# Six-block trunk of feed-forward, gated linear attention and spatial gating layers

A Trainium2 kernel in raw Bass, and a series of changes to it. Each change is traced through the code, then its result is given.

The kernel transposes 128-row token tiles into a feature-major stream x and runs the six blocks of PLAN over it: four feed-forward blocks, one gated linear attention block and one spatial gating block. The sync engine loads weight chunks into two slots of raw. The scalar engine rounds each chunk into whi or next_hi, the vector engine takes the remainder into wlo or next_lo, and the tensor engine adds up three matmul terms per tile in PSUM banks. The vector and scalar engines empty those banks, and the pool engine shares the norm arithmetic and some of the loads. Explicit semaphores order everything: landed, w_hi, w_lo and w_used count chunks, tile_out counts emptied tiles, and const_in and small_in count loads of small constants.

## The inputs

The reference program's inputs, by name, type and shape:

~~~text
x_prompt: float32 [1, 256, 1024]
x_sample: float32 [8, 16, 1024]
state_gla: float32 [1, 8, 4, 128, 256]
norm_pre: float32 [2, 3, 1024]
norm_post: float32 [2, 3, 1024]
ffn_w_gate: float32 [2, 2, 1024, 4096]
ffn_w_up: float32 [2, 2, 1024, 4096]
ffn_w_down: float32 [2, 2, 4096, 1024]
gla_w_in: float32 [1, 1024, 3088]
gla_w_gate2: float32 [1, 16, 512]
gla_b_gate: float32 [1, 512]
gla_norm: float32 [1, 256]
gla_w_out: float32 [1, 1024, 1024]
sgu_w_in: float32 [1, 1024, 6144]
sgu_b_in: float32 [1, 6144]
sgu_ln_g: float32 [1, 3072]
sgu_ln_b: float32 [1, 3072]
sgu_w_s: float32 [1, 4, 128, 128]
sgu_b_s: float32 [1, 4, 128]
sgu_w_out: float32 [1, 3072, 1024]
~~~

## The kernel

This version passes the check below. Parts that the changes do not touch are left out, as marked.

~~~python
from contextlib import ExitStack
import concourse.bass as bass
from concourse import mybir
F32 = mybir.dt.float32
F32R = mybir.dt.float32r
U32 = mybir.dt.uint32
ALU = mybir.AluOpType
ACT = mybir.ActivationFunctionType
P = 128
WIDE = 256
KT = 8
BANK = 512
RMS_EPS = 1e-6
def build_trunk(nc, a, outs, plan):
    seq, D = a["x_prompt"].shape[1:]
    dec_batch, dec_seq = a["x_sample"].shape[:2]
    NP = seq // P
    NT = NP + 1
    TOK = NT * P
    DK = D // P
    FF = a["ffn_w_gate"].shape[-1]
    FK = FF // P
    assert dec_batch * dec_seq == P and DK == KT and TOK <= BANK
    FFN_CHUNKS = 2 * FF // WIDE + FF // (P * KT) * (D // WIDE)
    DOWN_STEPS = FK // KT
    QUARTERS = D // WIDE
    HEADS, DH, DV = a["state_gla"].shape[2:]
    VT = DV // P
    RANK = a["gla_w_gate2"].shape[1]
    GLA_TAU = 16.0
    GCH = 64
    assert DH == P and DV == WIDE and HEADS * DV == D and dec_seq <= GCH
    Q_CHUNKS = HEADS * DH // WIDE
    V_TILE = 4 * Q_CHUNKS
    R_TILE = V_TILE + HEADS * NT
    R_AT = 2 * Q_CHUNKS + HEADS
    OUT_AT = R_AT + HEADS
    DEC_BANKS = (3, 7, 2, 3)
    GLA_CHUNKS = OUT_AT + QUARTERS
    HALF = a["sgu_ln_g"].shape[1]
    SPATIAL = a["sgu_w_s"].shape[1]
    LN_EPS = 1e-5
    V_CHUNKS = HALF // WIDE
    SGU_STEPS = HALF // (P * KT)
    SGU_CHUNKS = 2 * V_CHUNKS + SGU_STEPS * QUARTERS
    U_TILE = NT * V_CHUNKS
    SGU_OUT_TILE = U_TILE + HALF // P
    PER_SET = KT * P // WIDE
# ... lines 49 to 58 left out
    CHUNKS = chunk0[-1]
# ... lines 60 to 63 left out
    with ExitStack() as ctx:
        def sb(name, shape, dt=F32):
            return ctx.enter_context(nc.sbuf_tensor(name + "_sb", shape, dt))
        def shared(*wanted):
            with ExitStack() as scope:
                return [scope.enter_context(nc.sbuf_tensor(name + "_sb", shape, dt))
                        for name, shape, dt in wanted]
        def sem(name):
            return ctx.enter_context(nc.semaphore(name))
# ... lines 73 to 131 left out
        NEXT = 2
        y_rows, = shared(("y_rows", [P, NT, D], F32))
        x_rows = yg[:, :, :].rearrange("p k t -> p (k t)").rearrange("p (n d) -> p n d", n=NT)
        banks = [ctx.enter_context(nc.psum_tensor(f"bank{i}", [P, BANK], F32)) for i in range(8)]
        proj = banks[:4]
        NPROJ = len(proj)
        free_banks = banks[2:]
        stat = banks[4]
        const_in = sem("const_in")
        small_in = sem("small_in")
        x_in = [sem(f"x_in{i}") for i in range(2)]
        landed = [sem(f"landed{i}") for i in range(2)]
        w_hi = sem("w_hi")
        w_lo = sem("w_lo")
        w_used = sem("w_used")
        y_first = sem("y_first")
        tile_out = sem("tile_out")
        consts_ready = sem("consts_ready")
        xt_ready = sem("xt_ready")
# ... lines 151 to 234 left out
        def v_at(i, t):
            at = i % PER_SET * WIDE
            return v_set[i // PER_SET][:, t, at:at + WIDE]
        def gain(g, b, k):
            kind, layer, which = plan[b]
            return g[:, bass.ds((layer * 3 + which) * DK + k, 1)]
# ... lines 241 to 248 left out
        @block.sync
        def _(sp):
            def by_k(w):
                return w.rearrange("(k p) c -> p k c", p=P)
            sp.dma_start(raw[:, 0], by_k(a["ffn_w_gate"][0, 0])[:, :, 0:WIDE]).then_inc(landed[0], 16)
            sp.dma_start(ident_tri[:, :, :], a["ident_tri"]).then_inc(const_in, 16)
            for i, half in enumerate((slice(0, D // 2), slice(D // 2, D))):
                sp.dma_start(x_rows[:, 0:NP, half], xp[:, :, half]).then_inc(x_in[i], 16)
                sp.dma_start(x_rows[:, NP, half], xs[:, half]).then_inc(x_in[i], 16)
                if i == 0:
                    sp.dma_start(g_pre[:, :], a["gain_pre"]).then_inc(const_in, 16)
            def load(n, src, slot, first=False):
                if not first:
                    sp.wait_ge(w_lo, n - 1)
                sp.dma_start(raw[:, slot], src).then_inc(landed[slot], 16)
            for b, (kind, layer, which) in enumerate(plan):
                n0 = chunk0[b]
                if kind == "ffn":
                    i = which // 2
                    gate, up = by_k(a["ffn_w_gate"][layer, i]), by_k(a["ffn_w_up"][layer, i])
                    down = by_k(a["ffn_w_down"][layer, i])
                    if b > 0:
                        load(n0, gate[:, :, 0:WIDE], 0)
                    load(n0 + 1, up[:, :, 0:WIDE], 1, b == 0)
                    if b == 0:
                        sp.dma_start(g_post[:, :], a["gain_post"]).then_inc(small_in, 16)
                        sp.dma_start(g_head[:, :], a["gain_head"]).then_inc(small_in, 16)
                        sp.dma_start(u_bias[:, :], a["u_bias"]).then_inc(small_in, 16)
                        sp.dma_start(pair_mask[:, :], a["pair_mask"]).then_inc(small_in, 16)
                    with sp.Fori(1, FF // WIDE) as it:
                        load(n0 + 2 * it, gate[:, :, bass.ds(it * WIDE, WIDE)], 0)
                        load(n0 + 2 * it + 1, up[:, :, bass.ds(it * WIDE, WIDE)], 1)
                    with sp.Fori(0, QUARTERS) as q:
                        for step in range(DOWN_STEPS):
                            load(n0 + 2 * FF // WIDE + DOWN_STEPS * q + step,
                                 down[:, KT * step:KT * step + KT, bass.ds(q * WIDE, WIDE)], step % 2)
                if kind == "gla":
                    w_in, w_out = by_k(a["gla_w_in"][layer // 2]), by_k(a["gla_w_out"][layer // 2])
# ... lines 287 to 304 left out
            for half in range(2):
                for t in range(NT):
                    g = half * NT + t
                    sp.wait_ge(yt_out, g + 1)
                    dst = (yp[:, t, :] if t < NP else ys)[:, half * BANK:(half + 1) * BANK]
                    sp.dma_start(dst, y_rows[:, t, half * BANK:(half + 1) * BANK]).then_inc(stored, 16)
            sp.wait_ge(stored, 16 * 2 * NT)
        @block.scalar
        def _(act):
            def round_chunk(n, slot, first=False):
                act.wait_ge(landed[slot], 8 * (n - slot) + 16)
                if not first:
                    act.wait_ge(w_used, n - 1)
                act.activation(whi[:, slot], raw[:, slot], ACT.Copy).then_inc(w_hi, 1)
            def round_next(n):
                act.wait_ge(landed[1], 8 * (n - 1) + 16)
                act.activation(next_hi[:, :, :], raw[:, 1], ACT.Copy).then_inc(w_hi, 1)
            def hi_x(b, k):
                act.wait_ge(x_new, DK * b + k + 1)
                act.activation(xhi[:, k, :], x[:, k, :], ACT.Copy, scale=gain(g_pre, b, k)).then_inc(x_hi, 1)
            def square_x(k):
                act.activation(yg[:, k, :], x[:, k, :], ACT.Square).then_inc(x_sq, 1)
            def pre_factor(b):
                act.wait_ge(factor_ready, stat0[b] + 1)
                act.activation(r_pre[:, :], stat[:, 0:TOK], ACT.Copy).then_inc(pre_read, 1)
            def output(b, n1, steps, started=False):
                def group(q, parity):
                    for step in range(steps):
                        n = n1 + q * steps + step
                        if n + 1 >= CHUNKS or started and n == n1:
                            continue
                        round_chunk(n + 1, (steps * parity + step + 1) % 2)
                        if n + 1 == chunk0[b + 1]:
                            round_next(n + 2)
                    for j in range(2):
                        m = 2 * q + j
                        if j == 0:
                            act.wait_ge(y_first, QUARTERS * b + q + 1)
                        else:
                            act.wait_ge(w_used, n1 + (q + 1) * steps)
                        act.wait_ge(y_acc, DK * b + max(m, 1))
                        psum = proj[2 * parity + j][:, 0:TOK]
                        act.activation(sq[:, j, :], psum, ACT.Square).then_inc(y_sq, 1)
                        act.activation(yg[:, bass.ds(m, 1), :], psum, ACT.Copy,
                                       scale=gain(g_post, b, m)).then_inc(tile_out, 1)
                for q in range(QUARTERS):
                    group(q, q % 2)
                act.wait_ge(factor_ready, stat0[b + 1])
                act.wait_ge(y_scaled, 2 * b + 1)
                act.activation(acc[:, :], stat[:, 0:TOK], ACT.Copy).then_inc(post_read, 1)
            round_chunk(0, 0, True)
            act.wait_ge(const_in, 32)
            for k in range(DK):
                hi_x(0, k)
                if k == 5:
                    round_next(1)
            act.wait_ge(small_in, 64)
            act.wait_ge(xt_ready, DK)
            for k in range(DK):
                square_x(k)
            for b, (kind, layer, which) in enumerate(plan):
                n0 = chunk0[b]
                if b > 0:
                    for k in range(DK):
                        hi_x(b, k)
                        square_x(k)
                if kind == "ffn":
                    f0 = ff0[b]
                    def silu(it):
                        for j in range(2):
                            act.wait_ge(tile_out, tile0[b] + 4 * it + j + 1)
                            act.activation(h_gate[:, j, :], h_gate[:, j, :], ACT.Silu).then_inc(silu_ready, 1)
                    def round_h(it):
                        for j in range(2):
                            act.wait_ge(prod_ready, f0 + 2 * it + j + 1)
                            act.activation(hhi[:, bass.ds(2 * it + j, 1), :], h_up[:, j:j + 1, :], ACT.Copy)\
                               .then_inc(h_hi, 1)
# ... lines 382 to 391 left out
                if kind == "gla":
                    def tile_cols(buf, t):
                        return buf[:, :, t * P:(t + 1) * P]
# ... lines 395 to 406 left out
                    for t in range(NT):
                        act.wait_ge(g_abs, t + 1)
                        act.activation(log_g_rows[:, t, :], log_g_rows[:, t, :], ACT.Exp, scale=-1.0)\
                           .then_inc(g_exp, 1)
                    for t in range(NT):
                        act.wait_ge(g_exp, t + 1)
                        act.activation(log_g_rows[:, t, :], log_g_rows[:, t, :], ACT.Ln, bias=ones[:, 0:1])\
                           .then_inc(g_log, 1)
                    round_chunk(n0 + 5, 1)
                    round_chunk(n0 + 6, 0)
                    for t in range(NT):
                        act.wait_ge(b_copied, t + 1)
                        act.activation(tile_cols(e_pos, t), tile_cols(b_cum, t), ACT.Exp, scale=1 / GLA_TAU)\
                           .then_inc(b_exp, 1)
                        act.activation(tile_cols(e_neg, t), tile_cols(b_cum, t), ACT.Exp, scale=-1 / GLA_TAU)\
                           .then_inc(b_exp, 1)
                    act.wait_ge(b_diff, 2)
                    act.activation(k_dec[:, :, :], k_dec[:, :, :], ACT.Exp, scale=1 / GLA_TAU).then_inc(d_exp, 1)
                    round_chunk(n0 + 7, 1)
                    round_chunk(n0 + 8, 0)
                    def round_o(h):
                        for i in range(VT):
                            act.wait_ge(o_gated, VT * h + i + 1)
                            act.activation(ohi[:, VT * h + i, :], ot[:, i, :], ACT.Copy).then_inc(o_hi, 1)
                    for h in range(HEADS):
                        act.wait_ge(k_turned, h + 1)
                        act.activation(k_rows[:, :], banks[3][:, 0:TOK], ACT.Copy).then_inc(k_out, 1)
                        round_chunk(n0 + R_AT + h + 1, (h + 1) % 2)
# ... lines 435 to 442 left out
                        for i in range(VT):
                            act.activation(ot[:, i, :], banks[5 + i][:, 0:TOK], ACT.Copy,
                                           scale=g_head[:, i:i + 1]).then_inc(o_out, 1)
                        for i in range(VT):
                            act.wait_ge(tile_out, tile0[b] + R_TILE + VT * h + i + 1)
                            act.activation(r_silu[:, VT * h + i, :], r_silu[:, VT * h + i, :], ACT.Silu)\
                               .then_inc(r_silu_done, 1)
# ... lines 450 to 452 left out
                if kind == "sgu":
                    def v_gelu(i):
                        for t in range(NT):
                            act.wait_ge(tile_out, tile0[b] + NT * i + t + 1)
                            act.activation(v_at(i, t), v_at(i, t), ACT.Gelu).then_inc(v_act, 1)
                    def round_u(i):
                        for j in range(2):
                            c = 2 * i + j
                            act.wait_ge(u_prod, c + 1)
                            act.activation(uhi[c // KT][:, c % KT, :], u_tile[:, j, :], ACT.Copy).then_inc(u_hi, 1)
# ... lines 463 to 469 left out
                    for i in range(V_CHUNKS):
# ... lines 471 to 473 left out
                        for j in range(2):
                            c = 2 * i + j
                            act.wait_ge(tile_out, tile0[b] + U_TILE + c + 1)
                            act.activation(u_tile[:, j, :], u_tile[:, j, :], ACT.Gelu, bias=u_bias[:, c:c + 1])\
                               .then_inc(u_act, 1)
# ... lines 479 to 486 left out
        def _(dve):
            def split_chunk(n, slot):
                dve.wait_ge(w_hi, n + 1)
                dve.tensor_tensor(wlo[:, slot], raw[:, slot], whi[:, slot].bitcast(F32), ALU.subtract)\
                   .then_inc(w_lo, 1)
            def lo_x(b, k):
                dve.wait_ge(x_hi, DK * b + k + 1)
                dve.scalar_tensor_tensor(xlo[:, k, :], x[:, k, :], gain(g_pre, b, k), xhi[:, k, :].bitcast(F32),
                                         ALU.mult, ALU.subtract).then_inc(x_lo, 1)
            def split_next(n):
                dve.wait_ge(w_hi, n + 1)
                dve.tensor_tensor(next_lo[:, :, :], raw[:, 1], next_hi[:, :, :].bitcast(F32), ALU.subtract)\
                   .then_inc(w_lo, 1)
            def mean(s, features, scale=1.0):
                dve.wait_ge(sums_ready, s + 1)
                dve.tensor_scalar(mean_sq[:, :], stat[:, TOK:TOK + NT], 1 / (features * scale ** 2),
                                  RMS_EPS / scale ** 2, ALU.mult, ALU.add).then_inc(mean_ready, 1)
            def spread(s, buf):
                dve.wait_ge(rstd_ready, s + 1)
                dve.tensor_tensor(diag[:, :].rearrange("p (t f) -> p t f", t=NT),
                                  ident_tri[:, 0:1, :].to_broadcast([P, NT, P]),
                                  rstd[:, buf, :].to_broadcast([P, NT, P]), ALU.mult).then_inc(diag_ready, 1)
# ... lines 509 to 516 left out
            def output(b, n1, steps, started=False):
                if b > 0:
                    dve.wait_ge(y_scaled_pool, (DK - 2) * b)
                dve.memset(acc[:, :], 0.0).then_inc(y_acc, 1)
                for q in range(QUARTERS):
                    for step in range(steps):
                        n = n1 + q * steps + step
                        if n + 1 >= CHUNKS or started and n == n1:
                            continue
                        split_chunk(n + 1, (n + 1) % 2)
                        if n + 1 == chunk0[b + 1]:
                            split_next(n + 2)
                    for j in range(2):
                        m = 2 * q + j
                        if m == DK - 1:
                            continue
                        dve.wait_ge(y_sq, DK * b + m + 1)
                        dve.wait_ge(y_acc, DK * b + 1 + m)
                        dve.tensor_tensor(acc[:, :], acc[:, :], sq[:, j, :], ALU.add).then_inc(y_acc, 1)
            dve.memset(ones[:, :], 1.0).then_inc(consts_ready, 1)
            split_chunk(0, 0)
            dve.wait_ge(const_in, 32)
            for k in range(DK):
                dve.wait_ge(xt_ready, k + 1)
                dve.tensor_copy(x[:, k, :], free_banks[k % len(free_banks)][:, 0:TOK]).then_inc(x_new, 1)
                if k > 0:
                    lo_x(0, k - 1)
            lo_x(0, DK - 1)
            split_next(1)
            for b, (kind, layer, which) in enumerate(plan):
                n0, T0, last = chunk0[b], tile0[b], b == len(plan) - 1
                if kind == "ffn":
                    f0 = ff0[b]
                    def gate(it, first):
                        dve.wait_ge(w_used, n0 + 2 * it + 1)
                        for j in range(2):
                            if not first:
                                dve.wait_ge(prod_ready, f0 + 2 * it + j - 1)
                            dve.tensor_tensor(h_gate[:, j, :], proj[j][:, 0:TOK], r_pre[:, :], ALU.mult)\
                               .then_inc(tile_out, 1)
                    def product(it, first):
                        T, f = T0 + 4 * it + 2, f0 + 2 * it
                        dve.wait_ge(w_used, n0 + 2 * it + 2)
                        for j in range(2):
                            if not first:
                                dve.wait_ge(h_lo, f + j - 1)
                            dve.tensor_tensor(h_up[:, j, :], proj[2 + j][:, 0:TOK], r_pre[:, :], ALU.mult)\
                               .then_inc(tile_out, 1)
                        for j in range(2):
                            dve.wait_ge(tile_out, T + j + 1)
                            dve.wait_ge(silu_ready, f + j + 1)
                            dve.tensor_tensor(h_up[:, j, :], h_up[:, j, :], h_gate[:, j, :], ALU.mult)\
                               .then_inc(prod_ready, 1)
# ... lines 570 to 578 left out
                    split_chunk(n0 + 4, 0)
                    with dve.Fori(2, FF // WIDE) as it:
                        product(it - 1, False)
                        split_chunk(n0 + 2 * it + 1, 1)
                        gate(it, False)
                        split_chunk(n0 + 2 * it + 2, 0)
                    product(FF // WIDE - 1, False)
                    output(b, n0 + 2 * FF // WIDE, DOWN_STEPS)
                if kind == "gla":
                    dve.wait_ge(small_in, 64)
                    dve.memset(scores[:, :], 0.0).then_inc(scores_out, 1)
                    dve.wait_ge(wz_split, 1)
                    dve.tensor_tensor(wz_lo[:, :, :], wz[:, :, :], wz_hi[:, :, :].bitcast(F32), ALU.subtract)\
                       .then_inc(wz_split, 1)
                    pre_acc(b)
                    mean(stat0[b], D)
                    spread(stat0[b], 0)
                    dve.wait_ge(z_mm, 1)
                    for t in range(NT):
# ... lines 598 to 601 left out
                    def evac_qk(i):
                        dve.wait_ge(w_used, n0 + i + 1)
                        which_qk, at = divmod(i, Q_CHUNKS)
                        for j in range(2):
                            dve.scalar_tensor_tensor(qk[:, 2 * at + j, which_qk, :], proj[2 * (i % 2) + j][:, 0:TOK],
                                                     (DH ** -0.5, 1.0)[which_qk], r_pre[:, :], ALU.mult, ALU.mult)\
                               .then_inc(tile_out, 1)
                    def evac_v(h):
                        dve.wait_ge(w_used, n0 + 2 * Q_CHUNKS + h + 1)
                        for t in range(NT):
                            dve.tensor_scalar(v_rows[:, t, h * DV:(h + 1) * DV], proj[(NT * h + t) % NPROJ][:, 0:DV],
                                              rstd[:, 0, t:t + 1], None, ALU.mult).then_inc(tile_out, 1)
                    evac_qk(0)
                    split_chunk(n0 + 3, 1)
                    evac_qk(1)
                    split_chunk(n0 + 4, 0)
                    evac_qk(2)
                    for t in range(NT):
                        dve.wait_ge(g_log, t + 1)
                        dve.scalar_tensor_tensor(log_g_rows[:, t, :], banks[5 + t][:, :], 0.0, log_g_rows[:, t, :],
                                                 ALU.min, ALU.subtract).then_inc(g_done, 1)
                    split_chunk(n0 + 5, 1)
                    evac_qk(3)
                    evac_v(0)
                    split_chunk(n0 + 6, 0)
                    dve.wait_ge(z_mm, 4)
                    for t in range(NT):
                        dve.tensor_copy(b_cum[:, :, t * P:(t + 1) * P],
                                        banks[5 + t][:, :].rearrange("p (h t) -> p h t", h=HEADS))\
                           .then_inc(b_copied, 1)
                    dve.wait_ge(b_copied, NT)
                    for at, size, span in ((0, seq, GCH), (seq, P, dec_seq)):
                        cut = lambda buf: buf[:, :, at:at + size].rearrange("p h (c l) -> p h c l", l=span)
                        dve.tensor_tensor(cut(k_dec), cut(b_cum)[:, :, :, span - 1:span].to_broadcast(
                                              [P, HEADS, size // span, span]), cut(b_cum), ALU.subtract)\
                           .then_inc(b_diff, 1)
                    evac_v(1)
                    dve.wait_ge(d_exp, 1)
                    for h in range(HEADS):
                        dve.tensor_tensor(k_dec[:, h, :], k_dec[:, h, :], qk[:, h, 1, :], ALU.mult)\
                           .then_inc(k_decayed, 1)
                    split_chunk(n0 + 7, 1)
                    evac_v(2)
                    dve.wait_ge(b_exp, 2 * NT)
                    for h in range(HEADS):
                        dve.tensor_tensor(qk[:, h, 0, :], qk[:, h, 0, :], e_pos[:, h, :], ALU.mult)
                        dve.tensor_tensor(qk[:, h, 1, :], qk[:, h, 1, :], e_neg[:, h, :], ALU.mult)\
                           .then_inc(qk_ready, 1)
                    split_chunk(n0 + 8, 0)
                    evac_v(3)
# ... lines 652 to 666 left out
                    for h in range(HEADS):
                        if h > 0:
                            spread(stat0[b] + h, 1)
                        dve.wait_ge(scores_mm, h + 1)
                        if h == 0:
                            dve.wait_ge(scores_out, 1)
                        for t in range(NT):
                            cols = slice(t * P, (t + 1) * P)
                            dve.copy_predicated(scores[:, cols], tri_tok[t].bitcast(U32), banks[2][:, cols])\
                               .then_inc(scores_out, 1)
                        dve.wait_ge(tile_out, T0 + R_TILE)
                        for i in range(2):
                            dve.tensor_scalar(v_pair[:, i, :], v_rows[:, NP, h * DV:(h + 1) * DV],
                                              pair_mask[:, i:i + 1], None, ALU.mult).then_inc(vp_done, 1)
                        for c in range(seq // GCH):
                            product = banks[7 if c % 2 == 0 else 2][:, c // 2 * DV:(c // 2 + 1) * DV]
# ... lines 683 to 697 left out
                        for c in range(dec_batch):
                            dve.wait_ge(dec_mm, dec_batch // 2 * h + c // 2 + 1)
                            last_token = seq + (c + 1) * dec_seq - 1
                            state = s0[:, h % 2, c, :]
                            dve.scalar_tensor_tensor(state, state, e_pos[:, h, last_token:last_token + 1],
                                                     banks[DEC_BANKS[c // 2]][:, c % 2 * DV:(c % 2 + 1) * DV],
                                                     ALU.mult, ALU.add).then_inc(dec_done, 1)
                        mean(stat0[b] + 1 + h, DV)
                        dve.wait_ge(w_used, n0 + R_AT + h + 1)
                        for i in range(VT):
                            dve.tensor_tensor(r_silu[:, VT * h + i, :], proj[i][:, 0:TOK], r_pre[:, :], ALU.mult)\
                               .then_inc(tile_out, 1)
                    spread(stat0[b] + HEADS, 1)
                    split_chunk(n0 + OUT_AT + 1, 1)
# ... lines 712 to 722 left out
                    def v_stats(i):
                        for t in range(NT):
                            dve.wait_ge(v_act, NT * i + t + 1)
                            dve.bn_stats(ln_stats[:, t, i, :], v_at(i, t)).then_inc(v_stat, 1)
                    def normalise(i):
                        for t in range(NT):
                            dve.tensor_scalar(v_at(i, t), v_at(i, t), ln_mean_var[:, t, 0:1], ln_rstd[:, t:t + 1],
                                              ALU.subtract, ALU.mult).then_inc(ln_norm, 1)
# ... lines 731 to 805 left out
            def power(s, buf):
                pool.wait_ge(mean_ready, s + 1)
                pool.tensor_tensor(rstd[:, buf, :], mean_sq[:, :], minus_half[:, :].to_broadcast([P, NT]), ALU.pow)\
                    .then_inc(rstd_ready, 1)
            def pre_acc(b):
                for k in (0, 2):
                    pool.wait_ge(x_sq, DK * b + k + 2)
                    pool.tensor_tensor(yg[:, k, :], yg[:, k, :], yg[:, k + 1, :], ALU.add).then_inc(x_acc_pool, 1)
                power(stat0[b], 0)
# ... lines 815 to 818 left out
                    def load_s0(h):
                        pool.dma_start(s0[:, h % 2], a["state_gla"][layer // 2, :, h].rearrange("b p v -> p b v"))\
                            .then_inc(s0_in[h % 2], 16)
# ... lines 822 to 834 left out
                    def load_bias(i):
                        pool.dma_start(feat_rows[:, i % 2, 0, :], a["sgu_b_in"][j:j + 1, HALF + i * WIDE:
                                       HALF + (i + 1) * WIDE].to_broadcast([P, WIDE])).then_inc(rows_in[i % 2], 16)
# ... lines 838 to 874 left out
                    def load_ln(i):
                        for which_row, name in enumerate(("sgu_ln_g", "sgu_ln_b")):
                            pool.dma_start(feat_rows[:, i % 2, which_row, :], a[name][j:j + 1, i * WIDE:(i + 1) * WIDE]
                                           .to_broadcast([P, WIDE])).then_inc(rows_in[i % 2], 16)
# ... lines 879 to 926 left out
        def _(pe):
            def multiply(out, slot, k, j, rhs_hi, rhs_lo, start, stop):
                cols = slice(j * P, (j + 1) * P)
                w_hi_part, w_lo_part = weights[slot]
                pe.matmul(out, w_hi_part[:, k, cols], rhs_hi, start=start, stop=False)
                pe.matmul(out, w_hi_part[:, k, cols], rhs_lo, start=False, stop=False)
                return pe.matmul(out, w_lo_part[:, k, cols], rhs_hi, start=False, stop=stop)
            def sums(part, last=None, ready=0):
                for t in range(NT):
                    mm = pe.matmul(stat[:, TOK + t:TOK + t + 1], part[:, t * P:(t + 1) * P], ones[:, 0:1],
                                   start=t == 0, stop=last is None, skip_group_check=True)
                if last is not None:
                    pe.wait_ge(y_sq, ready)
                    for t in range(NT):
                        mm = pe.matmul(stat[:, TOK + t:TOK + t + 1], last[:, t * P:(t + 1) * P], ones[:, 0:1],
                                       start=False, stop=t == NT - 1, skip_group_check=True)
                mm.then_inc(sums_ready, 1)
            def factors(s):
                pe.wait_ge(diag_ready, s + 1)
                pe.matmul(stat[:, 0:TOK], ones[:, :], diag[:, :], start=True, stop=True).then_inc(factor_ready, 1)
# ... lines 947 to 952 left out
            def first_chunk(b):
                pe.wait_ge(w_lo, chunk0[b] + 1)
                if b > 0:
                    pe.wait_ge(tile_out, tile0[b])
                for k in range(KT):
                    pe.wait_ge(x_hi, DK * b + k + 1)
# ... lines 959 to 979 left out
            def pre_sums(b):
                pe.wait_ge(x_acc, 3 * (b + 1))
                if b > 0:
                    pe.wait_ge(post_read, b)
                sums(yg[:, 4, :])
# ... lines 985 to 990 left out
            def output(b, n1, T1, steps, rhs, in_order=False):
                def group(q, parity):
                    if in_order and q == 0:
                        pe.wait_ge(tile_out, T1)
                        pe.wait_ge(w_lo, n1 + 1)
                        for k in range(KT):
                            if k == KT // 2:
                                factors(stat0[b] + HEADS)
                            pe.wait_ge(rhs(0)[2], k + 1)
                            for j in range(2):
                                mm = multiply(proj[j][:, 0:TOK], 0, k, j, rhs(0)[0][:, k, :], rhs(0)[1][:, k, :],
                                              k == 0, k == KT - 1)
                                if k == KT - 1:
                                    mm.then_inc((y_first, w_used)[j], 1)
                        return
                    pe.wait_ge(tile_out, T1 + 2 * q - 2)
                    for step in range(steps):
                        n = n1 + q * steps + step
                        pe.wait_ge(w_lo, n + 1)
                        ready, count = rhs(step)[2:]
                        if not in_order:
                            pe.wait_ge(ready, count)
                        for j in range(2):
                            for k in range(KT):
                                hi, lo = rhs(step)[:2]
                                mm = multiply(proj[2 * parity + j][:, 0:TOK], (steps * parity + step) % 2, k, j,
                                              hi[:, k, :], lo[:, k, :], step == k == 0,
                                              step == steps - 1 and k == KT - 1)
                            if j == 0 and step == steps - 1:
                                mm.then_inc(y_first, 1)
                        mm.then_inc(w_used, 1)
                pairs_of_groups(pe, group, in_order)
                pe.wait_ge(y_acc, DK * (b + 1))
                pe.wait_ge(pre_read, b + 1)
                if kind == "gla":
                    pe.wait_ge(o_scaled, HEADS * VT)
                sums(acc, sq[:, 1, :], DK * (b + 1))
                factors(stat0[b + 1] - 1)
            pe.wait_ge(const_in, 32)
            pe.wait_ge(consts_ready, 2)
            for k in range(DK):
                if k % (DK // 2) == 0:
                    pe.wait_ge(x_in[2 * k // DK], 32)
                if k >= len(free_banks):
                    pe.wait_ge(x_new, k - len(free_banks) + 1)
                for t in range(NT):
                    last = pe.transpose(free_banks[k % len(free_banks)][:, t * P:(t + 1) * P], x_rows[:, t, k * P:(k + 1) * P],
                                        ident)
                last.then_inc(xt_ready, 1)
            for b, (kind, layer, which) in enumerate(plan):
                n0, T0 = chunk0[b], tile0[b]
                first_chunk(b)
                if kind == "ffn":
                    pe.wait_ge(w_lo, n0 + 2)
                    tile(2, NEXT, 0)
                    pre_sums(b)
                    tile(3, NEXT, 1, lambda: factors(stat0[b])).then_inc(w_used, 1)
                    with pe.Fori(1, FF // WIDE) as it:
                        for slot in range(2):
                            pe.wait_ge(w_lo, n0 + 2 * it + slot + 1)
                            pe.wait_ge(tile_out, T0 + 4 * it + 2 * slot - 2)
                            tile(2 * slot, slot, 0)
                            tile(2 * slot + 1, slot, 1).then_inc(w_used, 1)
# ... lines 1054 to 1056 left out
                if kind == "gla":
# ... lines 1058 to 1065 left out
                    mm.then_inc(z_mm, 1)
                    def x_tile(i, j, midway=None):
                        return tile(2 * (i % 2 if i < 2 * Q_CHUNKS else 0) + j, i % 2, j, midway)
                    def v_chunk(h, after_first=None):
                        i = 2 * Q_CHUNKS + h
                        pe.wait_ge(w_lo, n0 + i + 1)
                        for t in range(NT):
                            T = T0 + V_TILE + NT * h + t
                            pe.wait_ge(tile_out, T - NPROJ + 1)
                            out = proj[(NT * h + t) % NPROJ][:, 0:DV]
                            for k in range(KT):
                                mm = multiply_rows(out, i % 2, k, t, k == 0, k == KT - 1)
                            if t == 0 and after_first:
                                after_first()
                        mm.then_inc(w_used, 1)
                    pe.wait_ge(w_lo, n0 + 2)
                    tile(2, NEXT, 0)
                    pre_sums(b)
# ... lines 1084 to 1088 left out
                    mm.then_inc(z_mm, 1)
                    pe.wait_ge(w_lo, n0 + 3)
                    pe.wait_ge(tile_out, T0 + 2)
                    x_tile(2, 0)
                    pe.wait_ge(z_turned, 2)
# ... lines 1094 to 1097 left out
                    mm.then_inc(z_mm, 1)
                    x_tile(2, 1).then_inc(w_used, 1)
                    pe.wait_ge(w_lo, n0 + 4)
                    pe.wait_ge(tile_out, T0 + 4)
                    x_tile(3, 0)
                    x_tile(3, 1).then_inc(w_used, 1)
                    v_chunk(0)
                    def cumulate():
                        pe.wait_ge(g_done, NT)
                        for t in range(NT):
                            for h in range(HEADS):
                                mm = pe.matmul(banks[5 + t][:, h * P:(h + 1) * P],
                                               log_g_rows[:, t, h * P:(h + 1) * P], tri_tok[t], start=True, stop=True)
                        mm.then_inc(z_mm, 1)
                    for h in range(1, HEADS):
                        v_chunk(h, cumulate if h == 1 else None)
                    pe.wait_ge(tile_out, T0 + R_TILE)
                    pe.wait_ge(b_copied, NT)
                    for h in range(HEADS):
                        s = stat0[b] + 1 + h
                        q_h, k_h, v_h = qk[:, h, 0, :], qk[:, h, 1, :], v_rows[:, :, h * DV:(h + 1) * DV]
                        pe.wait_ge(qk_ready, h + 1)
                        if h > 0:
                            pe.wait_ge(dec_done, dec_batch * h)
                        for t in range(NT):
                            cols = slice(t * P, (t + 1) * P)
                            mm = pe.matmul(banks[2][:, cols], k_h[:, cols], q_h[:, cols], start=True, stop=True)
                        mm.then_inc(scores_mm, 1)
                        pe.wait_ge(k_decayed, h + 1)
                        for t in range(NT):
                            mm = pe.transpose(banks[3][:, t * P:(t + 1) * P], k_dec[:, h, t * P:(t + 1) * P], ident)
                        mm.then_inc(k_turned, 1)
                        if h > 0:
                            factors(s - 1)
                        pe.wait_ge(w_lo, n0 + R_AT + h + 1)
                        pe.wait_ge(tile_out, T0 + R_TILE + VT * h)
                        x_tile(R_AT + h, 0)
                        pe.wait_ge(k_out, h + 1)
                        pe.wait_ge(scores_out, 1 + NT * (h + 1))
                        for c in (0, 2, 1, 3):
                            rows, t = slice(c % 2 * GCH, (c % 2 + 1) * GCH), c // 2
                            mm = pe.matmul(banks[7 if c % 2 == 0 else 2][:, t * DV:(t + 1) * DV],
                                           k_rows[rows, t * P:(t + 1) * P], v_h[rows, t, :], start=True, stop=True)
                            if t == 1:
                                mm.then_inc(kv_mm, 1)
                        if h > 0:
# ... lines 1144 to 1156 left out
                        def states():
# ... lines 1158 to 1167 left out
                            for j in range(dec_batch // 2):
                                rows = slice(j * 2 * dec_seq, (j + 1) * 2 * dec_seq)
                                if j == dec_batch // 2 - 1:
                                    pe.wait_ge(dec_done, dec_batch * h + 2)
                                pe.matmul(banks[DEC_BANKS[j]][:, :], k_rows[rows, NP * P:TOK],
                                          v_pair[rows, :, :].rearrange("p i v -> p (i v)"), start=True, stop=True)\
# ... lines 1174 to 1177 left out
                            sums(acc)
                        x_tile(R_AT + h, 1, states).then_inc(w_used, 1)
                    output(b, n0 + OUT_AT, T0 + R_TILE + HEADS * VT, 1, lambda step: (ohi, olo, o_lo, 0), True)
                if kind == "sgu":
                    def v_tile(i, parity4, t):
                        second = isinstance(i, int) and i == 1
                        if not (second and t > 0):
                            pe.wait_ge(tile_out, NT * i + (T0 + t - NPROJ + 1))
                        out = banks[4 + t] if second and t > 0 else proj[(NT * parity4 + t) % NPROJ]
                        for k in range(KT):
# ... lines 1188 to 1190 left out
                    for i in range(1, 4):
                        pe.wait_ge(w_lo, n0 + i + 1)
                        for t in range(NT):
                            mm = v_tile(i, i, t)
# ... lines 1195 to 1199 left out
                        if i == 3:
                            pe.wait_ge(tile_out, T0 + 2 * NT)
                            pe.wait_ge(ws_in, 16 * (dec_batch + 2))
                            for which_w in range(2):
                                for g in range(SPATIAL):
# ... lines 1205 to 1207 left out
                    with pe.Fori(1, V_CHUNKS // 4) as it:
                        for c in range(4):
                            pe.wait_ge(w_lo, n0 + 4 * it + c + 1)
                            for t in range(NT):
                                mm = v_tile(4 * it + c, c, t)
# ... lines 1213 to 1251 left out
def laid_out(inputs):
    import numpy as np
    def columns(g):
        return np.ascontiguousarray(g.reshape(-1, P).T)
    return {"gain_pre": columns(inputs["norm_pre"]), "gain_post": columns(inputs["norm_post"]),
            "gain_head": columns(inputs["gla_norm"]), "u_bias": columns(inputs["sgu_b_in"])}
PLAN = [("ffn", 0, 0), ("gla", 0, 1), ("ffn", 0, 2), ("ffn", 1, 0), ("sgu", 1, 1), ("ffn", 1, 2)]
def kernel(**inputs):
# ... lines 1260 to 1265 left out
    a = {name: nc.dram_tensor(name, value.shape, mybir.dt.from_np(value.dtype), kind="ExternalInput").ap()
# ... lines 1267 to 1273 left out
    outs = {name: nc.dram_tensor(name, shape, F32, kind="ExternalOutput").ap() for name, shape in shapes.items()}
# ... lines 1275 to 1278 left out
~~~

## The check

Each version is built for the chip and then run in the instruction-level simulator with its race detector on. The run must end, and the outputs must be finite and agree with the reference within bounds. A version can fail by a data race (a PSUM bank conflict among them), a semaphore race, a deadlock, NaN or inf, wrong values, a read of memory that it has not written, or a refusal by the build. The simulator fills memory that was never written with NaN and refuses most reads of bytes that still belong to an earlier tile.

## Change 1, to the kernel above

~~~diff
--- before.py
+++ after.py
@@ -585,7 +585,6 @@
                     product(FF // WIDE - 1, False)
                     output(b, n0 + 2 * FF // WIDE, DOWN_STEPS)
                 if kind == "gla":
-                    dve.wait_ge(small_in, 64)
                     dve.memset(scores[:, :], 0.0).then_inc(scores_out, 1)
                     dve.wait_ge(wz_split, 1)
                     dve.tensor_tensor(wz_lo[:, :, :], wz[:, :, :], wz_hi[:, :, :].bitcast(F32), ALU.subtract)\
~~~

The change removes the vector engine's wait for small_in to reach 64 at the start of the gla block. Two things are to be checked: whether the read of pair_mask that fills v_pair is ordered after its load through semaphores that follow the scalar engine's wait on small_in, and whether every other vector-engine read of a buffer loaded under small_in is ordered likewise.

`v_pair` is filled from `pair_mask`, one of four loads that each add 16 to `small_in`, so 64 is their full sum. The scalar engine keeps `act.wait_ge(small_in, 64)`. Only `round_chunk(0, 0, True)` and `round_next(1)` increment `w_hi` ahead of it, so every `w_hi` count from 3 upward is made behind that wait in the scalar engine's FIFO queue. The vector engine's `output` in the first ffn block calls `split_next(n + 2)` at n + 1 = `chunk0[1]`, which waits for `w_hi` at `chunk0[1]` + 2. The load is thus ordered before the vector engine at the point where the removed line stood, well ahead of the `v_pair` write.

The other three buffers are `g_post`, `g_head` and `u_bias`. Their printed readers, `gain(g_post, b, m)`, `scale=g_head[:, i:i + 1]` and `bias=u_bias[:, c:c + 1]`, are all scalar instructions. The vector engine's `lo_x` reads `g_pre`, which is counted by `const_in`. Any vector instruction of the gla block or later follows the same `w_hi` wait in its own queue, so this order covers it too.

Verdict: it passes the check.

Result: the version passed the check.

## Change 2, to the kernel above

~~~diff
--- before.py
+++ after.py
@@ -1111,7 +1111,6 @@
                         mm.then_inc(z_mm, 1)
                     for h in range(1, HEADS):
                         v_chunk(h, cumulate if h == 1 else None)
-                    pe.wait_ge(tile_out, T0 + R_TILE)
                     pe.wait_ge(b_copied, NT)
                     for h in range(HEADS):
                         s = stat0[b] + 1 + h
~~~

The change removes the tensor engine's wait for tile_out to reach T0 + R_TILE before the loop over heads. Two things are to be checked: whether x_tile(R_AT, 0) and the first reads of v_h come after the evac_v work they depend on, and whether the first head's writes to banks[2] and banks[3] come after evac_v(3) has read proj[2] and proj[3].

In pass h = 0 the line `pe.wait_ge(tile_out, T0 + R_TILE + VT * h)` still stands ahead of `x_tile(R_AT + h, 0)`. `R_TILE` counts the 8 increments of `evac_qk` and all of `evac_v`. The tile's write to `proj[0]` and the later matmuls that read `v_h` therefore come after every evacuation, and this place holds.

The score matmuls into `banks[2]` stand above that line. The four chunks of `for c in (0, 2, 1, 3)` give 256 prompt tokens, so NT is 3. `evac_v(3)` then reads `proj[(NT * h + t) % NPROJ]` for indices 9, 10 and 11: banks 1, 2 and 3. Its read of `banks[2]` brings `tile_out` to T0 + 19, but the largest count the tensor engine has waited for is T0 + 16, in `v_chunk(3)`. What is left is `b_copied` at NT and `qk_ready` at 1, which the vector engine gives before `split_chunk(n0 + 8, 0)` and `evac_v(3)`. The scores can overwrite `banks[2]` while that evacuation still reads its values. The transposes into `banks[3]` have the same fault, later in the tensor engine's order.

Verdict: it fails with a data race.

Result: the version failed with a data race.

~~~text
PsumBankConflict: PSUM bank conflict (core 0): DVE READ(bank2) and the earlier PE WRITE(bank2) both use PSUM bank 2, partitions 0-31, and nothing orders them: the earlier instruction is PE instruction #2916 and engine DVE is only synchronized with PE instructions through #2913. Two engines may not access one 2048-byte PSUM bank within the same 32-partition quadrant at the same time, reads included and whether or not their bytes overlap (here partitions 0-127 on PE and 0-127 on DVE): the bank is one single-ported RAM per partition and the hardware does not arbitrate. On trn2 the NEFF runs to completion and NRT reports TRAINIUM_NC_ERROR_TYPE_PSUM_COLLISION (NRT_EXEC_COMPLETED_WITH_ERR, code 1004), a colliding read can return corrupted data and a colliding Activation or DVE write is mostly dropped; measured for every pairing of a PE write, an Activation read or write and a DVE read or write in one block, clean across quadrants and across banks. Order the two with a semaphore wait, or put them on different banks. (neuron-cc's scheduler fences such pairs, in a pass concourse does not run; Tile serializes the accesses to each PSUM bank.)
[cut]
~~~

## Change 3, to the kernel above

~~~diff
--- before.py
+++ after.py
@@ -358,7 +358,6 @@
                 hi_x(0, k)
                 if k == 5:
                     round_next(1)
-            act.wait_ge(small_in, 64)
             act.wait_ge(xt_ready, DK)
             for k in range(DK):
                 square_x(k)
~~~

The change removes the scalar engine's wait for small_in to reach 64 ahead of the square_x loop. Two things are to be checked: whether the scalar engine's first read of g_post, in output of the first ffn block, is ordered after that buffer's load, and whether its reads of g_head and u_bias are ordered after their loads by the vector engine's wait on small_in.

The sync engine issues the `g_post` load before the loops that load later chunks. In `output` the scalar engine calls `round_chunk(n + 1, ...)` ahead of its first `scale=gain(g_post, b, m)`. For n = n1 that call waits for `landed[1]` at 8 * n1 + 16, the full sum of the n1 / 2 + 1 slot-1 loads up to chunk n1 + 1, whose load follows `g_post` on the same queue. Both transfers have 128 partitions outermost, so each uses all 16 DMA engines. The Trainium skill's page "DMA: Bandwidth & Descriptors" states that each engine's semaphore increment lands only after every earlier write from that engine. All 16 increments of the later load therefore put `g_post` in place.

`dve.wait_ge(small_in, 64)` remains at the head of the gla block, and 64 is the sum of the four loads. The vector copies that increment `b_copied` stand behind it. The scalar engine waits for `b_copied` up to NT before its loop over heads, where `g_head` is first read. `u_bias` is read in the later sgu block on the same scalar queue, so both reads are ordered.

Verdict: it passes the check.

Result: the version passed the check.
